# A change to a kernel

A Trainium2 kernel in Tile for eight cores. Each change is traced through the code before it is run; then its result is given, and at the end why.

## The inputs

From the reference program:

~~~python
D_MODEL = 2048
BATCH = 1
SEQ = 512
DEPTH = 2
CONV_CH = 1024
CONV_GROUPS = 8
CONV_K = 31
MLA_HEADS = 8
QK_NOPE = 128
QK_ROPE = 64
V_HEAD = 128
Q_RANK = 512
KV_RANK = 512
ROPE_BASE = 10000.0
Q_BLOCK = 128
MLA_WIDTH = MLA_HEADS * V_HEAD
HGRN_HEADS = 16
HGRN_EXPAND = 128
HGRN_FDIM = HGRN_HEADS * HGRN_EXPAND
HGRN_HEAD_V = D_MODEL // HGRN_HEADS
HGRN_CHUNK = 64
EPS = 1e-6
N_EVEN = (DEPTH + 1) // 2
N_ODD = DEPTH // 2
EVEN_MIX = CONV_CH + MLA_WIDTH
EVEN_IN = 3 * CONV_CH + Q_RANK + KV_RANK + QK_ROPE + MLA_WIDTH
ODD_IN = 2 * HGRN_FDIM + 2 * D_MODEL
kernel_name = "hybrid_conv_mla_hgrn2_gated"
_drawn_inputs = setup_float32
def setup_float32(seed: int = 0) -> dict:
    key = jax.random.key(0)
    ks = jax.random.split(key, 18)
    def nrm(k, shape, scale):
        return jax.random.normal(k, shape, jnp.float32) * scale
    def gain(k, shape):
        return 1.0 + 0.02 * jax.random.normal(k, shape, jnp.float32)
    return {
        "x": nrm(ks[0], (BATCH, SEQ, D_MODEL), 1.0),
        "ev_norm_g": gain(ks[1], (N_EVEN, D_MODEL)),
        "ev_w_in": nrm(ks[2], (N_EVEN, D_MODEL, EVEN_IN), D_MODEL ** -0.5),
        "conv_w": nrm(ks[3], (N_EVEN, CONV_K, CONV_CH), CONV_K ** -0.5),
        "conv_b": nrm(ks[4], (N_EVEN, CONV_CH), 0.02),
        "conv_ln_g": gain(ks[5], (N_EVEN, CONV_CH)),
        "conv_ln_b": nrm(ks[6], (N_EVEN, CONV_CH), 0.02),
        "mla_q_norm_g": gain(ks[7], (N_EVEN, Q_RANK)),
        "mla_w_uq": nrm(ks[8], (N_EVEN, Q_RANK, MLA_HEADS, QK_NOPE + QK_ROPE), Q_RANK ** -0.5),
        "mla_kv_norm_g": gain(ks[9], (N_EVEN, KV_RANK)),
        "mla_w_ukv": nrm(ks[10], (N_EVEN, KV_RANK, MLA_HEADS, QK_NOPE + V_HEAD), KV_RANK ** -0.5),
        "ev_w_out": nrm(ks[11], (N_EVEN, EVEN_MIX, D_MODEL), EVEN_MIX ** -0.5),
        "od_norm_g": gain(ks[12], (N_ODD, D_MODEL)),
        "od_w_in": nrm(ks[13], (N_ODD, D_MODEL, ODD_IN), D_MODEL ** -0.5),
        "hgrn_lb_logits": nrm(ks[14], (DEPTH, HGRN_FDIM), 0.5),
        "hgrn_norm_g": gain(ks[15], (N_ODD, HGRN_HEAD_V)),
        "od_w_out": nrm(ks[16], (N_ODD, D_MODEL, D_MODEL), D_MODEL ** -0.5),
        "final_norm_g": gain(ks[17], (D_MODEL,)),
    }
def setup_float32(seed=0):
    import zlib
    import numpy as np
    out = dict(_drawn_inputs(seed))
    spreads = {}
    factors = {'ev_norm_g': 4.98,
     'conv_b': 12.136,
     'conv_ln_g': 27.148,
     'conv_ln_b': 27.199,
     'mla_q_norm_g': 8.0,
     'mla_kv_norm_g': 8.0,
     'od_norm_g': 8.511,
     'hgrn_norm_g': 37.979,
     'final_norm_g': 7.983}
    for name, (base, spread) in spreads.items():
        noise = np.random.default_rng([zlib.crc32(name.encode()), seed]).standard_normal(out[name].shape)
        drawn = base * np.exp(spread * noise) if base else spread * noise
        out[name] = __import__('jax').numpy.asarray(drawn.astype(out[name].dtype))
    for name, factor in factors.items():
        out[name] = (out[name] * factor).astype(out[name].dtype)
    return out
def setup_inputs():
    return {k: jnp.asarray(v).astype(jnp.bfloat16) for k, v in setup_float32(0).items()}
~~~

## The kernel

This version passes the check below. Parts that the changes do not touch are left out, as marked.

~~~python
from contextlib import ExitStack
import numpy as np
from concourse import mybir
import concourse.bass as bass
F32 = mybir.dt.float32
BF = mybir.dt.bfloat16
U16 = mybir.dt.uint16
F16 = mybir.dt.float16
ALU = mybir.AluOpType
ACT = mybir.ActivationFunctionType
AX = mybir.AxisListType
R8 = ("core_a", "core_b", "hbm")
# ... lines 13 to 28 left out
def _consts():
# ... lines 30 to 35 left out
    bfc = np.concatenate([ident, neg, dup], axis=1)
    inv = 1.0 / (10000.0 ** (np.arange(0, 64, 2, dtype=np.float32) / np.float32(64)))
    ang = np.arange(512, dtype=np.float32)[None, :] * inv.astype(np.float32)[:, None]
    cs = np.concatenate([np.cos(ang), np.cos(ang), -np.sin(ang), np.sin(ang)], axis=0)
    pair = (p[:, None] // 2 == p[None, :] // 2).astype(np.float32)
    perm = (p[None, :] == (p[:, None] % 2) * 64 + p[:, None] // 2).astype(np.float32)
    own = []
    for r in range(8):
        own += [cs[:, r * 64:(r + 1) * 64], np.tile(np.arange(8)[None, :] == r, (128, 1))]
    f32c = np.concatenate([cs, pair] + own, axis=1).astype(np.float32)
    f16c = np.concatenate([ident, ones, center, perm], axis=1)
    s, t = p[:, None], p[None, :]
    masks = [(s == t)]
    for h in (1, 2, 4, 8, 16):
        masks.append((s // (2 * h) == t // (2 * h)) & ((s // h) % 2 == 0) & ((t // h) % 2 == 1))
    mk = np.concatenate([m.astype(np.float32) for m in masks], axis=1)
    return bfc, f32c, f16c, mk
def kernel(tc, ins, outs):
    nc = tc.nc
    V, S, G, T = nc.vector, nc.scalar, nc.gpsimd, nc.tensor
    bfc_np, f32c_np, f16c_np, mk_np = _consts()
    import ml_dtypes
    bfc_d = nc.inline_tensor(bfc_np.astype(ml_dtypes.bfloat16), name="bfc_d")
    f32c_d = nc.inline_tensor(f32c_np.astype(np.float32), name="f32c_d")
    f16c_d = nc.inline_tensor(f16c_np.astype(np.float16), name="f16c_d")
    mk_d = nc.inline_tensor(mk_np.astype(np.uint16), name="mk_d")
    x = ins["x"][0]
    out = outs[0][0]
    W_in = ins["ev_w_in"][0]
    W_od = ins["od_w_in"][0]
    pid = nc.sync.partition_id()
    with tc.sbuf_pool(name="pp", bufs=1) as P, tc.psum_pool(name="ps", bufs=1) as PS, ExitStack() as es:
        es1 = ExitStack()
        P1 = es1.enter_context(tc.sbuf_pool(name="p1", bufs=1))
        K = es1.enter_context(tc.sbuf_pool(name="k1", bufs=2))
        def pmm(name="mm"):
            return PS.tile([128, 512], F32, name=name, tag="mm", bufs=6)
        def ptp(name="tp", dt=BF):
            return PS.tile([128, 512 if dt == F32 else 1024], dt, name=name, tag="tp", bufs=2)
        mhalf = P.tile([128, 1], F32, name="mhalf")
        G.memset(mhalf[:], -0.5)
        def rpow(ap):
            G.tensor_tensor(ap, ap, mhalf[:].to_broadcast(list(ap.shape)), op=ALU.pow)
        turn = [0]
        def bcast(src, mine, name):
            turn[0] += 1
            with tc.collective(replica_groups=GROUP, shared_outs=[src[:]], sems=1, stream=turn[0]) as cc:
                inc = cc.remote_dma_broadcast_einops(src[:], mine[:], remote_sem=cc.sems[0], repeat="R p f -> S p R f")
                cc.wait_inc(cc.sems[0], inc, acquire=[src[:]])
        bfc = P.tile([128, 384], BF, name="bfc")
        f32c = P.tile([128, 512], F32, name="f32c")
        dupf = P.tile([128, 128], F32, name="dupf")
        f16c = P.tile([128, 512], F16, name="f16c")
        ident, neg, dup = (bfc[:, i * 128:(i + 1) * 128] for i in range(3))
        cs = f32c[:]
        identh, onesh, centerh, permh = (f16c[:, i * 128:(i + 1) * 128] for i in range(4))
        rows = P1.tile([128, 128], BF, name="rows")
        rowg = P1.tile([16, 128], BF, name="rowg")
        xh = P1.tile([128, 1024], BF, name="xh")
        wA = [P1.tile([128, 16, 128], BF, name=f"wA{i}") for i in range(5)]
        def loadA(i, off):
            nc.sync.dma_start(out=wA[i][:], in_=W_in[:, bass.ds(pid * 128 + off, 128)].rearrange("(k p) c -> p k c", p=128))
        nc.sync.dma_start(out=xh[:], in_=x[bass.ds(pid * 64, 64), :].rearrange("t (h c) -> (t h) c", h=2))
        nc.scalar.dma_start(out=dupf[:], in_=f32c_d[:, 512:640])
        nc.scalar.dma_start(out=f16c[:], in_=f16c_d[:])
        nc.scalar.dma_start(out=rowg[:], in_=ins["ev_norm_g"][:, :].rearrange("o (k c) -> (o k) c", c=128))
        nc.scalar.dma_start(out=bfc[:], in_=bfc_d[:])
        csx = P1.tile([128, 72], F32, name="csx")
        def loadA_part(i, off, p0, p1):
            for h in range(2):
                nc.sync.dma_start(out=wA[i][:, h * 8 + 2 * p0:h * 8 + 2 * p1, :],
                                  in_=W_in[bass.ds(h * 1024 + p0 * 256, (p1 - p0) * 256), bass.ds(pid * 128 + off, 128)].rearrange("(k p) c -> p k c", p=128))
        loadA(0, 3072)
        loadA_part(1, 0, 0, 2)
        nc.sync.dma_start(out=csx[:], in_=f32c_d[:, bass.ds(pid * 72 + 640, 72)])
        man = ExitStack()
        ET = mybir.EngineType
        man.enter_context(tc.manual_schedule(engines={ET.PE, ET.Activation, ET.DVE, ET.SP}))
        kbs = [[P.tile([128, 512], BF, name=f"kbs{h}{i}") for i in range(7)] for h in range(2)]
        qbs = [[P.tile([128, 512], BF, name=f"qbs{h}{i}") for i in range(7)] for h in range(2)]
# ... lines 116 to 124 stand in the diff
            (38, 4, ins["mla_kv_norm_g"][:, :].rearrange("o (k c) -> (o k) c", c=128)),
            (31, 1, ins["conv_b"][:, :]),
            (32, 1, ins["conv_ln_g"][:, :]),
            (33, 1, ins["conv_ln_b"][:, :]),
        ]
        for n_, (o, n, src) in enumerate(vec_src):
            nc.scalar.dma_start(out=rows[o:o + n, :], in_=src)
        rowb = P1.tile([7, 128], BF, name="rowb")
        vec_srcb = [
            (0, 2, ins["od_norm_g"][:, :].rearrange("o (k c) -> (o k) c", c=128)),
            (2, 4, ins["hgrn_lb_logits"][:, :].rearrange("l (k c) -> (l k) c", c=128)),
# ... lines 136 to 143 stand in the diff
        V.tensor_scalar(dg0[:], permh, ss0[:, 1:2], None, op0=ALU.mult)
        vpg = ptp("vpg")
        T.transpose(vpg[:, 0:16], rowg[:], ident[0:16, 0:16])
        g_ev = P.tile([128, 16], F32, name="g_ev")
        V.tensor_copy(g_ev[:], vpg[:, 0:16])
        mineH = [P1.tile([128, 256], F16, name=f"mineH{p}") for p in range(4)]
        evH = [P1.tile([128, 8, 256], F16, name=f"evH{p}") for p in range(4)]
        hps = [pmm(f"hps{b}") for b in range(4)]
        for j in range(8):
            T.matmul(hps[j // 2][:, (j % 2) * 128:(j % 2 + 1) * 128], lhsT=xh[:, j * 128:(j + 1) * 128], rhs=dg0[:], start=True, stop=True)
        for p in range(4):
            V.tensor_tensor(
                mineH[p][:].rearrange("p (j h t) -> p j h t", j=2, h=2),
                hps[p][:, 0:256].rearrange("p (j h t) -> p j h t", j=2, h=2),
                g_ev[:].rearrange("p (h j) -> p j h", h=2)[:, 2 * p:2 * p + 2, :].unsqueeze(3).to_broadcast([128, 2, 2, 64]), op=ALU.mult)
        warm = ptp("warm", F32)
        for _ in range(5):
            T.matmul(warm[:], lhsT=xh[:, 0:128], rhs=xh[:, 0:512], start=True, stop=True)
        with tc.collective(replica_groups=GROUP, shared_outs=[e[:] for e in evH], sems=4, stream="h") as cc:
            incs = [cc.remote_dma_broadcast_einops(evH[p][:], mineH[p][:], remote_sem=cc.sems[p], repeat="R p f -> S p R f") for p in range(4)]
            for p in range(4):
                cc.wait_inc(cc.sems[p], incs[p], acquire=[evH[p][:]])
        V.tensor_copy(wA[1][0:1, 4, 0:1], mineH[3][0:1, 0:1])
        V.tensor_copy(wA[1][0:1, 12, 0:1], mineH[3][0:1, 0:1])
        loadA_part(1, 0, 2, 4)
        for n_, (o, n, src) in enumerate(vec_srcb):
            nc.sync.dma_start(out=rowb[o:o + n, :], in_=src)
        loadA(2, 1024)
        wkp = P1.tile([128, 16, 64], BF, name="wkp")
        nc.sync.dma_start(out=wkp[:], in_=W_in[:, 4096:4160].rearrange("(k p) c -> p k c", p=128))
        loadA(4, 2048)
        wuq = P1.tile([128, 4, 192], BF, name="wuq")
        nc.sync.dma_start(out=wuq[:], in_=ins["mla_w_uq"][0, :, 0, :].rearrange("(k p) c -> p k c", p=128))
        wukv = P1.tile([128, 4, 256], BF, name="wukv")
        nc.sync.dma_start(out=wukv[:], in_=ins["mla_w_ukv"][0, :, 0, :].rearrange("(k p) c -> p k c", p=128))
        nc.sync.dma_start(out=f32c[:], in_=f32c_d[:, 0:512])
        xr = P.tile([128, 4, 256], BF, name="xr")
        wo1 = P.tile([128, 16, 256], BF, name="wo1")
        mk = P.tile([128, 6, 128], U16, name="mk")
        wB = [P.tile([128, 16, 256], BF, name=f"wB{i}") for i in range(4)]
        def srcB(off):
            return W_od[:, bass.ds(pid * 256 + off, 256)].rearrange("(k p) c -> p k c", p=128)
        def paced(first, after, dst, src):
            V.tensor_copy(first, after)
            nc.sync.dma_start(out=dst, in_=src)
        KORD = [(p, jj, h) for p in range(4) for jj in range(2) for h in range(2)]
        def kidx(p, jj, h):
            return h * 8 + 2 * p + jj
        def put_ss(dst, src, n):
            V.tensor_copy(dst[:, 0:n], src)
            V.tensor_tensor(dst[:, n:2 * n], src, dst[:, 0:n], op=ALU.subtract)
        def get_ss(dst, src):
            V.tensor_reduce(dst, src.rearrange("p r (c b) -> p b r c", c=2), axis=AX.XY, op=ALU.add)
        for t_ in kbs[0] + qbs[0] + kbs[1] + qbs[1] + Adiag:
            V.tensor_copy(t_[0:1, 0:1], mineH[3][0:1, 0:1])
            G.memset(t_[:], 0.0)
        def gemmA(i, part=range(16), ps=None):
            ps = ps or pmm(f"psA{i}")
            for n_ in part:
                p, jj, h = KORD[n_]
                T.matmul(ps[:].rearrange("p (r t) -> p r t", r=8), lhsT=wA[i][:, kidx(p, jj, h), :],
                         rhs=evH[p][:, :, (jj * 2 + h) * 64:(jj * 2 + h + 1) * 64], start=(n_ == 0), stop=(n_ == 15))
            return ps
        LW = 512 + 64 + 8
        mineL = P1.tile([128, LW], F16, name="mineL")
        ps = gemmA(0, range(12))
        vps = ptp("vps")
        T.transpose(vps[:, 0:42], rows[0:42, :], ident[0:42, 0:42])
        vec = P.tile([128, 64], F32, name="vec")
        V.tensor_copy(vec[:, 0:42], vps[:, 0:42])
        NT = 21
        cwh = P.tile([128, 31], F32, name="cwh")
        cw, cb, lng, lnb = vec[:, 0:31], vec[:, 31:32], vec[:, 32:33], vec[:, 33:34]
        g_od, ghn = vec[:, 42:44], vec[:, 48:49]
        gl = P.tile([128, 9], F32, name="gl")
        V.tensor_tensor(gl[:, 1:9], vec[:, 34:42], csx[:, 64:72], op=ALU.mult)
        V.tensor_reduce(gl[:, 0:1], gl[:, 1:9], axis=AX.X, op=ALU.add)
        gemmA(0, range(12, 16), ps)
        sqL = K.tile([128, 512], BF, name="sqL", bufs=1)
        S.activation(sqL[:], ps[:], ACT.Square)
# ... lines 224 to 255 left out
        @op("Mpk")
# ... lines 257 to 260 left out
        @op("Mvpb")
# ... lines 262 to 264 left out
        @op("Mkp0")
        def _():
            V.tensor_tensor(kp0[:], D["pk"][:, 0:64], csx[:, 0:64], op=ALU.mult)
        @op("Mdupm")
        def _():
            T.matmul(pss[:, 64:128], lhsT=dup, rhs=kp0[:], start=True, stop=True)
        @op("MmLc")
# ... lines 272 to 274 left out
        @op("MpcA")
# ... lines 276 to 282 left out
        @op("Mtg")
        def _():
            D["tg"] = K.tile([128, 512], F32, name="tg", tag="tg", bufs=1)
            S.activation(D["tg"][:], ps_g[:], ACT.Tanh, scale=0.5)
        @op("Mu")
        def _():
            V.scalar_tensor_tensor(u[:, 32:544], D["tg"][:], 1.0, ps_v[:], op0=ALU.add, op1=ALU.mult)
        @op("MdgA")
# ... lines 291 to 294 left out
        def tapD(j):
            @op(f"Mtap{j - NT}")
            def _():
# ... lines 298 to 300 left out
                else:
                    V.scalar_tensor_tensor(acc[:], us, cwh[:, j:j + 1], acc[:], op0=ALU.mult, op1=ALU.add)
        for j in range(NT, 31):
            tapD(j)
        @op("Mconv")
# ... lines 306 to 309 left out
        yb = K.tile([128, 512], F16, name="yb", bufs=1)
        @op("Myb")
        def _():
            V.scalar_tensor_tensor(yb[:], D["y"][:], cb, acc[:], op0=ALU.add, op1=ALU.add)
        @op("Mvc")
        def _():
            V.tensor_copy(vec[:, 42:49], D["vpb"][:, 0:7])
        @op("Mlb1")
        def _():
            V.tensor_tensor(der[:, 36:38], vec[:, 44:46], vec[:, 46:48], op=ALU.subtract)
        @op("Mlb2")
        def _():
            S.activation(der[:, 38:40], der[:, 36:38], ACT.Tanh, scale=0.5)
        @op("Mlb3")
        def _():
            V.tensor_scalar(lbm1, der[:, 38:40], 1.0, -0.5, op0=ALU.add, op1=ALU.mult)
            V.tensor_scalar(oml, der[:, 38:40], 1.0, 0.5, op0=ALU.add, op1=ALU.mult)
        saz = P1.tile([128, 512], F32, name="saz")
        @op("Maz0")
        def _():
            D["z"] = gemmA(4, range(2))
        @op("Maz1")
        def _():
            gemmA(4, range(2, 16), D["z"])
        @op("Mtzz")
        def _():
            D["tz"] = K.tile([128, 512], F32, name="tz", bufs=1)
            S.activation(D["tz"][:], D["z"][:], ACT.Tanh, scale=0.5)
        @op("Msaz")
        def _():
            V.scalar_tensor_tensor(saz[:], D["tz"][:], 1.0, D["z"][:], op0=ALU.add, op1=ALU.mult)
        @op("Mpc0")
# ... lines 342 to 345 left out
        @op("Mpc1")
# ... lines 347 to 350 left out
        ln_sb = K.tile([128, 512], F16, name="ln_sb", bufs=1)
        ln_ss = K.tile([128, 8], F32, name="ln_ss", bufs=1)
        @op("Msq")
        def _():
            jk = K.tile([128, 128], BF, name="ln_jk", bufs=1)
            for c in range(4):
                S.activation(jk[:], D["c"][c // 2][:, (c % 2) * 128:(c % 2 + 1) * 128], ACT.Square, accum_out=ln_ss[:, c:c + 1])
            G.tensor_scalar(ln_ss[:, 4:8], ln_ss[:, 0:4], 1.0 / 128, EPS, op0=ALU.mult, op1=ALU.add)
            rpow(ln_ss[:, 4:8])
        @op("Mlsb")
# ... lines 361 to 363 left out
        @op("Mdgl")
        def _():
            D["ldg"] = []
            for c in range(4):
                dg = K.tile([128, 128], F16, name="dgl", bufs=4)
                V.tensor_scalar(dg[:], identh, ln_ss[:, 4 + c:5 + c], None, op0=ALU.mult)
                D["ldg"].append(dg)
        @op("Mlnn")
# ... lines 372 to 375 left out
        y2 = K.tile([128, 512], F32, name="y2", bufs=1)
        ty = K.tile([128, 512], F32, name="ty", bufs=1)
        mineA = P1.tile([128, 512], BF, name="mineA")
        evA = P.tile([128, 8, 512], BF, name="evA")
        @op("My2")
        def _():
            S.activation(y2[:], D["yn"][:], ACT.Identity, scale=der[:, 40:41], bias=der[:, 41:42])
        @op("Mty")
        def _():
            S.activation(ty[:], D["yn"][:], ACT.Tanh, scale=lng2, bias=lnb2)
        @op("Ms1")
        def _():
            D["s1"] = K.tile([128, 512], F32, name="s1", tag="tg", bufs=1)
            V.tensor_tensor(D["s1"][:], y2[:], saz[:], op=ALU.mult)
        @op("MmA")
        def _():
            V.scalar_tensor_tensor(mineA[:], ty[:], 1.0, D["s1"][:], op0=ALU.add, op1=ALU.mult)
# ... lines 393 to 403 left out
        @op("Mwrot")
# ... lines 405 to 408 left out
        @op("Mssl")
        def _():
            get_ss(ssl[:, 1, :], evL[:, 4:8, 576:584])
            get_ss(ssl[:, 0, :], evL[:, 0:4, 576:584])
            G.tensor_scalar(rk[:], ssl[:, 1, :], 1.0 / 512, EPS, op0=ALU.mult, op1=ALU.add)
            rpow(rk[:])
            G.tensor_scalar(rq[:], ssl[:, 0, :], 192.0 / 512, 192 * EPS, op0=ALU.mult, op1=ALU.add)
            rpow(rq[:])
        @op("MkpT")
        def _():
            V.tensor_copy(kpT[:].rearrange("p (r t) -> p r t", r=8), evL[:, :, 512:576])
        @op("Mdgk")
        def _():
            D["dgk"] = []
            for b in range(4):
                dg = K.tile([128, 128], F16, name="dgk", bufs=4)
                V.tensor_scalar(dg[:], identh, rk[:, b:b + 1], None, op0=ALU.mult)
                D["dgk"].append(dg)
        @op("Mrkps")
# ... lines 428 to 431 left out
        @op("Mrkbc")
# ... lines 433 to 439 left out
        @op("MkTp")
        def _():
            D["kTp"] = projT(lambda k: wukv[:, k, 0:128], 4)
        @op("MkT")
        def _():
            V.tensor_tensor(kT[:], D["kTp"][:], rkb[:], op=ALU.mult)
        @op("Mpq")
        def _():
            D["pq"] = projT(lambda k: wuq[:, k, 0:128], 0)
        @op("MqT")
        def _():
            S.copy(qT[:], D["pq"][:])
        @op("Mpqp")
        def _():
            D["pqp"] = projT(lambda k: wrot[:, k, :], 0)
        @op("MqpT")
        def _():
            V.tensor_tensor(qpT[:], D["pqp"][:], cs, op=ALU.mult)
        @op("Mpsv")
# ... lines 459 to 463 left out
        @op("MvM")
        def _():
            for i in range(4):
                S.activation(vM[:, i, :], D["psv"][:, i * 128:(i + 1) * 128], ACT.Copy, scale=rk[:, i:i + 1])
# ... lines 468 to 470 left out
        mxs = [K.tile([128, 4], F32, name=f"mx{i}", bufs=1) for i in range(4)]
        pes = [K.tile([128, 512], F16, name=f"pe{i}", bufs=1) for i in range(4)]
        pTs = {}
        def attn(i):
# ... lines 475 to 484 left out
            def _():
                V.reduce_max(mx[:, 0:1], D["sc", i][:, 0:n], axis=AX.X)
                V.tensor_scalar(mx[:, 1:2], mx[:, 0:1], rq[:, i:i + 1], -1.0, op0=ALU.mult, op1=ALU.mult)
            @op(f"Me{i}")
            def _():
                S.activation(pe[:, 0:n], D["sc", i][:, 0:n], ACT.Exp, scale=rq[:, i:i + 1], bias=mx[:, 1:2], accum_out=mx[:, 2:3])
# ... lines 491 to 500 left out
            def _():
                pTs[i] = K.tile([128, n], F16, name=f"pT{i}", bufs=1)
# ... lines 503 to 510 left out
        for i in range(4):
            attn(i)
        def bz(a):
            cols = slice(a * 256, (a + 1) * 256)
            def mm(part):
                for n_ in part:
                    p, jj, h = KORD[n_]
                    T.matmul(D["bz", a][:, 0:256].rearrange("p (r t) -> p r t", r=4), lhsT=wA[3][:, kidx(p, jj, h), :],
                             rhs=evH[p][:, 4 * a:4 * a + 4, (jj * 2 + h) * 64:(jj * 2 + h + 1) * 64], start=(n_ == 0), stop=(n_ == 15))
            @op(f"Mbz{a}a")
            def _():
                D["bz", a] = pmm(f"ps_bz{a}")
                mm(range(8))
            @op(f"Mbz{a}b")
            def _():
                mm(range(8, 16))
            @op(f"Mtz{a}")
            def _():
                D["tb", a] = K.tile([128, 256], F32, name=f"tb{a}", bufs=1)
                S.activation(D["tb", a][:], D["bz", a][:, 0:256], ACT.Tanh, scale=0.5)
            @op(f"Msbz{a}")
            def _():
                V.scalar_tensor_tensor(sbz[:, cols], D["tb", a][:], 1.0, D["bz", a][:, 0:256], op0=ALU.add, op1=ALU.mult)
            @op(f"MmB{a}")
            def _():
                V.scalar_tensor_tensor(mineB[a][:], D["o", a][:, 0:256], 0.5, sbz[:, cols], op0=ALU.mult, op1=ALU.mult)
                bcast(evB[a], mineB[a], f"evB{a}")
        bz(0)
        bz(1)
        dum = P.tile([128, 2], F32, name="dum")
        @op("MdumA")
        def _():
            S.activation(dum[:, 0:1], ty[:, 0:1], ACT.Sigmoid, scale=0.0)
        m1 = [[P.tile([128, 256 + 4 * m], BF, name=f"m1_{h}{m}") for m in range(2)] for h in range(2)]
        sq1 = [P.tile([128, 512], BF, name=f"sq1{h}") for h in range(2)]
        px = {}
        def xhalf(h):
            def mm(m, ks):
                for k in ks:
                    rhs = evA[:, k, h * 256:(h + 1) * 256] if k < 8 else evB[h][:, k - 8, :]
                    T.matmul(px[h, m][:, 0:256], lhsT=wo1[:, k, m * 128:(m + 1) * 128], rhs=rhs, start=False, stop=(k == 15), skip_group_check=True)
            def group(m):
                @op(f"Mxr{h}{m}")
                def _():
                    px[h, m] = pmm(f"ps_x{m}")
                    for b in range(2):
                        T.matmul(px[h, m][:, b * 128:(b + 1) * 128], lhsT=xr[:, h * 2 + b, m * 128:(m + 1) * 128], rhs=ident, start=(b == 0), stop=False, skip_group_check=True)
                @op(f"Mlo{h}{m}")
                def _():
                    mm(m, range(8))
                @op(f"Mhi{h}{m}")
                def _():
                    mm(m, range(8, 16))
                @op(f"Mxm{h}{m}")
                def _():
                    V.tensor_scalar(m1[h][m][:, 0:256], px[h, m][:, 0:256], g_od[:, m:m + 1], None, op0=ALU.mult)
                @op(f"Mxq{h}{m}")
                def _():
                    S.activation(sq1[h][:, m * 256:(m + 1) * 256], px[h, m][:, 0:256], ACT.Square)
            group(0)
            group(1)
            @op(f"Mss{h}")
            def _():
                D["ss", h] = ps = pmm("pss1")
                for b in range(2):
                    for m in range(2):
                        T.matmul(ps[:, b:b + 1], lhsT=sq1[h][:, m * 256 + b * 128:m * 256 + (b + 1) * 128], rhs=onesh[:, 0:1], start=(m == 0), stop=(m == 1))
            @op(f"Mpss{h}")
            def _():
                put_ss(m1[h][1][:, 256:260], D["ss", h][:, 0:2], 2)
            for m in range(2):
                ops[f"Mex{h}{m}"] = lambda m=m: bcast(ev1[h][m], m1[h][m], f"ev1_{h}{m}")
            @op(f"Mkeep{h}")
            def _():
                for m in range(2):
                    S.copy(x1b[h][:, m * 256:(m + 1) * 256], px[h, m][:, 0:256])
# ... lines 587 to 607 stand in the diff
            ops.pop(n_)()
        man.close()
        es1.close()
        PP = P
        P = es.enter_context(tc.sbuf_pool(name="p2", bufs=1, reuse_waits="tile"))
        K = es.enter_context(tc.sbuf_pool(name="k2", bufs=2, reuse_waits="tile"))
        man.enter_context(tc.manual_schedule(engines={ET.PE, ET.Activation, ET.DVE, ET.SP}))
        x1b = [P.tile([128, 512], BF, name=f"x1b{h}") for h in range(2)]
        ev1 = [[P.tile([128, 8, 256 + 4 * m], BF, name=f"ev1_{h}{m}") for m in range(2)] for h in range(2)]
        def v4(ap, d):
            return ap.rearrange("p (n d) -> p n d", d=d)
        def hv(ap):
            return ap.rearrange("p (a t) -> p a t", a=2)
        wo2 = P.tile([128, 16, 256], BF, name="wo2")
        gfin = P.tile([128, 256], BF, name="gfin")
        vtok = P.tile([128, 4, 256], BF, name="vtok")
        A128 = [P.tile([128, 256], BF, name=f"A128_{h}") for h in range(2)]
        A256 = P.tile([128, 2, 2, 256], BF, name="A256")
        K256 = P.tile([128, 512], BF, name="K256")
        Q256 = P.tile([128, 512], BF, name="Q256")
        st = [dict(), dict()]
        @op("Wlate")
        def _():
            paced(wB[2][0:1, 0, 0:1], m1[1][1][0:1, 259:260], wB[2][:], srcB(4096))
            nc.sync.dma_start(out=wB[3][:], in_=srcB(6144))
            nc.sync.dma_start(out=wo2[:], in_=ins["od_w_out"][0].rearrange("(k p) c -> p k c", p=128))
            nc.sync.dma_start(out=gfin[:], in_=ins["final_norm_g"][:].partition_broadcast(128))
        def rb2(h):
            return st[h]["rb"][:].unsqueeze(1).to_broadcast([128, 2, 256])
        def dbl(buf, w, right, mul):
            b = v4(buf, 2 * w)
            sl = slice(w, 2 * w) if right else slice(0, w)
            V.tensor_tensor(b[:, :, sl], b[:, :, sl], mul.unsqueeze(2).to_broadcast([128, 512 // (2 * w), w]), op=ALU.mult)
        epst = P.tile([128, 1], F32, name="epst")
        G.memset(epst[:], EPS)
        m2 = [P.tile([128, 256], BF, name=f"m2_{i}") for i in range(4)]
        ev2 = [PP.tile([128, 8, 256], BF, name=f"ev2_{i}", tag=f"evB{i}") for i in range(2)]
        ev2 += [P.tile([128, 8, 256], BF, name=f"ev2_{i}") for i in range(2, 4)]
        def half(h):
            d = st[h]
            lv = lambda w: w.bit_length() - 2
            @op(f"st{h}")
            def _():
                ssx = P.tile([128, 2], F32, name=f"ssx{h}")
                get_ss(ssx[:], ev1[h][1][:, :, 256:260])
                d["r"] = r = P.tile([128, 2], F32, name=f"r1_{h}")
                G.tensor_scalar(r[:], ssx[:], 1.0 / 2048, EPS, op0=ALU.mult, op1=ALU.add)
                rpow(r[:])
                d["ep"] = P.tile([128, 2], F32, name=f"ep{h}")
                G.tensor_scalar(d["ep"][:], ssx[:], EPS / 2048, EPS * EPS, op0=ALU.mult, op1=ALU.add)
            @op(f"dg{h}")
            def _():
                d["dgs"] = []
                for b in range(2):
                    dg = K.tile([128, 128], F16, name="dg", bufs=4)
                    V.tensor_scalar(dg[:], identh, d["r"][:, b:b + 1], None, op0=ALU.mult)
                    d["dgs"].append(dg)
            @op(f"row{h}")
            def _():
                d["rps"] = pmm("r_ps")
                for b in range(2):
                    T.matmul(d["rps"][:, b * 128:(b + 1) * 128], lhsT=onesh, rhs=d["dgs"][b][:], start=True, stop=True)
            @op(f"rb{h}")
            def _():
                d["rb"] = P.tile([128, 256], F32, name=f"r1_bc{h}")
                S.copy(d["rb"][:], d["rps"][:, 0:256])
            def gemmB(c, sec):
                @op(f"{c}{h}a")
                def _():
                    d[c] = pmm(f"psB{sec}")
                    mm(0)
                @op(f"{c}{h}b")
                def _():
                    mm(1)
                def mm(m):
                    for hd in range(2):
# ... lines 684 to 689 left out
            def _():
                d["xf"] = K.tile([128, 512], F32, name="xf", bufs=1)
                V.tensor_tensor(hv(d["xf"][:]), hv(d["f"][:]), rb2(h), op=ALU.mult)
            @op(f"kg{h}")
            def _():
                d["KG"] = K.tile([128, 512], F32, name="KG", bufs=2)
                S.activation(d["KG"][:], d["xf"][:], ACT.Sigmoid, scale=-1.0)
            @op(f"f1{h}")
            def _():
                f1 = K.tile([128, 512], F32, name="f1", bufs=2)
                for hd in range(2):
                    S.activation(f1[:, hd * 256:(hd + 1) * 256], d["KG"][:, hd * 256:(hd + 1) * 256], ACT.Identity, scale=lbm1[:, hd:hd + 1], bias=1.0)
                d["tot"] = {1: f1}
            @op(f"kl{h}")
            def _():
                d["kl"] = K.tile([128, 512], BF, name="kl0", bufs=2)
                S.copy(d["kl"][:], d["KG"][:])
            @op(f"QF{h}")
            def _():
                d["QF"] = K.tile([128, 512], F32, name="QF", bufs=2)
# ... lines 710 to 713 left out
            def _():
                d["ql1"] = K.tile([128, 512], BF, name="ql1", bufs=2)
                S.copy(d["ql1"][:], d["QF"][:])
            @op(f"ql0{h}")
            def _():
                d["ql0"] = K.tile([128, 512], BF, name="ql0", bufs=2)
                for hd in range(2):
                    cols = slice(hd * 256, (hd + 1) * 256)
                    S.activation(d["ql0"][:, cols], d["q"][:, cols], ACT.Copy, scale=oml[:, hd:hd + 1])
            def tots(w):
                return d["tot"][w][:].rearrange("p (n d) -> p n d", d=2)
            def levels(w):
                @op(f"t{h}_{w}")
                def _():
                    tv = tots(w // 2)
                    d["tot"][w] = K.tile([128, 512 // w], F32, name=f"tot{w}", bufs=2)
                    V.tensor_tensor(d["tot"][w][:], tv[:, :, 0], tv[:, :, 1], op=ALU.mult)
                @op(f"K{h}_{w}")
                def _():
                    dbl(d["KG"][:], w // 2, False, tots(w // 2)[:, :, 1])
                @op(f"kb{h}_{w}")
                def _():
                    if w == 256:
                        S.copy(K256[:], d["KG"][:])
                    else:
                        S.copy(v4(kbs[h][lv(w)][:], 2 * w)[:, :, 0:w], v4(d["KG"][:], 2 * w)[:, :, 0:w])
                @op(f"Q{h}_{w}")
                def _():
                    dbl(d["QF"][:], w // 2, True, tots(w // 2)[:, :, 0])
                @op(f"qb{h}_{w}")
                def _():
                    if w == 256:
                        S.copy(Q256[:], d["QF"][:])
                    else:
                        S.copy(v4(qbs[h][lv(w)][:], 2 * w)[:, :, w:2 * w], v4(d["QF"][:], 2 * w)[:, :, w:2 * w])
            for w in (2, 4, 8, 16, 32, 64, 128, 256):
                levels(w)
            def tiles(w):
                @op(f"L{h}_{w}")
                def _():
                    kl = d["kl"] if w < 2 else kbs[h][lv(w)]
                    ql = d[f"ql{w}"] if w < 2 else qbs[h][lv(w)]
                    d["L", w] = ps = pmm("ps_A")
                    for c in range(4):
                        if w == 64:
                            T.matmul(ps[0:64, c * 64:(c + 1) * 64], lhsT=kl[:, c * 128:c * 128 + 64], rhs=ql[:, c * 128 + 64:(c + 1) * 128], start=True, stop=True)
                        else:
                            T.matmul(ps[:, c * 128:(c + 1) * 128], lhsT=kl[:, c * 128:(c + 1) * 128], rhs=ql[:, c * 128:(c + 1) * 128], start=True, stop=True)
                @op(f"T{h}_{w}")
                def _():
                    A4, p4 = v4(Adiag[h][:], 128), v4(d["L", w][:], 128)
                    if w <= 16:
                        V.copy_predicated(A4, mk[:, w.bit_length(), :].unsqueeze(1).to_broadcast([128, 4, 128]), p4)
                    elif w == 64:
                        S.copy(A4[0:64, :, 64:128], d["L", w][0:64, 0:256].rearrange("p (c t) -> p c t", c=4))
                    else:
                        for o in range(0, 128, 2 * w):
                            S.copy(A4[o:o + w, :, o + w:o + 2 * w], p4[o:o + w, :, o + w:o + 2 * w])
            for w in (0, 1, 2, 4, 8, 16, 32, 64):
                tiles(w)
            @op(f"L{h}_128")
            def _():
                d["L128"] = pmm("ps_A128")
                for hd in range(2):
                    T.matmul(d["L128"][:, hd * 128:(hd + 1) * 128], lhsT=kbs[h][6][:, hd * 256:hd * 256 + 128], rhs=qbs[h][6][:, hd * 256 + 128:hd * 256 + 256], start=True, stop=True)
            @op(f"T{h}_128")
            def _():
                S.copy(A128[h][:], d["L128"][:, 0:256])
            def blocks(b):
                i = h * 2 + b
                @op(f"i{h}{b}")
                def _():
                    d["i", b] = ps = pmm("ps_i")
                    for m in range(2):
                        for r in range(8):
                            T.matmul(ps[:, 0:256], lhsT=ev1[h][m][:, r, b * 128:(b + 1) * 128], rhs=wB[2][:, r * 2 + m, :],
                                     start=(m == 0 and r == 0), stop=(m == 1 and r == 7))
                @op(f"v{h}{b}")
                def _():
                    S.activation(vtok[:, i, :], d["i", b][:, 0:256], ACT.Copy, scale=d["r"][:, b:b + 1])
                @op(f"g{h}{b}")
                def _():
                    d["g", b] = ps = pmm("ps_g")
                    for m in range(2):
                        for r in range(8):
                            T.matmul(ps[:, 0:256], lhsT=ev1[h][m][:, r, b * 128:(b + 1) * 128], rhs=wB[3][:, r * 2 + m, :],
                                     start=(m == 0 and r == 0), stop=(m == 1 and r == 7))
                @op(f"sg{h}{b}")
                def _():
                    d["sg", b] = K.tile([128, 256], F32, name="sg1", bufs=1)
                    S.activation(d["sg", b][:], d["g", b][:, 0:256], ACT.Sigmoid, scale=d["r"][:, b:b + 1])
                @op(f"gt{h}{b}")
                def _():
                    d["gt", b] = K.tile([128, 256], F32, name="gate", bufs=4)
                    V.scalar_tensor_tensor(d["gt", b][:], d["g", b][:, 0:256], d["r"][:, b:b + 1], d["sg", b][:], op0=ALU.mult, op1=ALU.mult)
                @op(f"o{h}{b}")
                def _():
                    d["o", b] = ps = pmm("ps_oh")
                    for hd in range(2):
                        vs = slice(hd * 128, (hd + 1) * 128)
                        terms = []
                        if h == 1:
                            for s_ in range(2):
                                terms.append((A256[:, hd, s_, b * 128:(b + 1) * 128], vtok[:, s_, vs]))
                        if b == 1:
                            terms.append((A128[h][:, hd * 128:(hd + 1) * 128], vtok[:, h * 2, vs]))
                        terms.append((Adiag[h][:, hd * 256 + b * 128:hd * 256 + (b + 1) * 128], vtok[:, i, vs]))
                        for n_, (l_, r_) in enumerate(terms):
                            T.matmul(ps[:, vs], lhsT=l_, rhs=r_, start=(n_ == 0), stop=(n_ == len(terms) - 1))
                @op(f"s{h}{b}")
                def _():
                    d["so", b] = so = K.tile([128, 4], F32, name="so", bufs=4)
                    jk = K.tile([128, 128], BF, name="jo", bufs=2)
                    for hd in range(2):
                        S.activation(jk[:], d["o", b][:, hd * 128:(hd + 1) * 128], ACT.Square, accum_out=so[:, hd:hd + 1])
                    G.tensor_scalar(so[:, 2:4], so[:, 0:2], 1.0 / 128, d["ep"][:, b:b + 1], op0=ALU.mult, op1=ALU.add)
                    rpow(so[:, 2:4])
                @op(f"on{h}{b}")
                def _():
                    d["on", b] = on = K.tile([128, 256], BF, name="on", bufs=4)
                    for hd in range(2):
                        vs = slice(hd * 128, (hd + 1) * 128)
                        V.scalar_tensor_tensor(on[:, vs], d["o", b][:, vs], d["so", b][:, 2 + hd:3 + hd], d["gt", b][:, vs], op0=ALU.mult, op1=ALU.mult)
                @op(f"tr{h}{b}")
                def _():
                    d["tr", b] = tp = ptp("tpo")
                    for hd in range(2):
                        T.transpose(tp[:, hd * 128:(hd + 1) * 128], d["on", b][:, hd * 128:(hd + 1) * 128], ident)
                @op(f"m{h}{b}")
                def _():
                    V.tensor_scalar(m2[i][:], d["tr", b][:, 0:256], ghn, None, op0=ALU.mult)
                    bcast(ev2[i], m2[i], f"ev2_{i}")
            blocks(0)
            blocks(1)
        half(0)
        half(1)
        def far(hd):
            @op(f"L256{hd}")
            def _():
                st[0]["L256", hd] = ps = pmm("ps_A256")
                for s_ in range(2):
                    T.matmul(ps[:, s_ * 256:(s_ + 1) * 256], lhsT=K256[:, hd * 256 + s_ * 128:hd * 256 + (s_ + 1) * 128], rhs=Q256[:, hd * 256:(hd + 1) * 256], start=True, stop=True)
            @op(f"A256{hd}")
            def _():
                S.copy(A256[:, hd, :, :], st[0]["L256", hd][:].rearrange("p (s t) -> p s t", s=2))
        far(0)
        far(1)
        FW = 256 + 2
        def final(i):
            h, b = i // 2, i % 2
            d = st[h]
            @op(f"p{i}")
            def _():
                d["p", b] = ps = pmm("ps_f")
                for m in range(2):
                    T.matmul(ps[:, m * 128:(m + 1) * 128], lhsT=x1b[h][:, m * 256 + b * 128:m * 256 + (b + 1) * 128], rhs=ident, start=(m == 0), stop=False, skip_group_check=True)
                for k in range(16):
                    T.matmul(ps[:, 0:256], lhsT=ev2[i][:, k // 2, (k % 2) * 128:(k % 2 + 1) * 128], rhs=wo2[:, k, :], start=False, stop=(k == 15), skip_group_check=True)
            @op(f"jf{i}")
            def _():
                jf = K.tile([128, 256], BF, name="jf")
                d["sf", b] = K.tile([128, 1], F32, name="sf", bufs=4)
                S.activation(jf[:], d["p", b][:, 0:256], ACT.Square, accum_out=d["sf", b][:])
            @op(f"mf{i}")
            def _():
                d["mf", b] = P.tile([128, FW], BF, name=f"mf{i}")
                V.tensor_tensor(d["mf", b][:, 0:256], d["p", b][:, 0:256], gfin[:], op=ALU.mult)
            @op(f"ms{i}")
            def _():
                put_ss(d["mf", b][:, 256:258], d["sf", b][:], 1)
                d["ef", b] = P.tile([128, 8, FW], BF, name=f"ef{i}")
                bcast(d["ef", b], d["mf", b], f"ef{i}")
            @op(f"fa{i}")
            def _():
                d["rf", b] = K.tile([128, 2], F32, name="rf", bufs=4)
                get_ss(d["rf", b][:, 0:1], d["ef", b][:, :, 256:258])
            @op(f"fb{i}")
            def _():
                rf = d["rf", b]
                S.activation(rf[:, 1:2], rf[:, 0:1], ACT.Sqrt, scale=1.0 / 2048, bias=epst[:])
            @op(f"fc{i}")
            def _():
                rf = d["rf", b]
                V.reciprocal(rf[:, 0:1], rf[:, 1:2])
                of = K.tile([128, 8, 256], BF, name="of", bufs=2)
# ... lines 899 to 902 left out
        @op("dumS")
        def _():
            S.activation(dum[:, 1:2], st[1]["gt", 1][:, 0:1], ACT.Sqrt, scale=0.0, bias=epst[:])
# ... lines 906 to 908 left out
~~~

## The check

Each version is built for the chip and then run in the instruction-level simulator with its race detector on. The run must end, and the outputs must be finite and agree with the reference within bounds. A version can fail by a data race, a semaphore race, a deadlock, NaN or inf, wrong values, a read of memory that it has not written, or a refusal by the build. The simulator fills memory that was never written with NaN and refuses most reads of bytes that still belong to an earlier tile. Tile gives a tile its slot at its first write; tiles of one tag take their slots in the order in which the code first writes them, while other ready work may be reordered; a deadlock over slots is found when the kernel is built.

## Change 1, to the kernel above

~~~diff
--- before.py
+++ after.py
@@ -116,9 +116,9 @@
         Adiag = [P.tile([128, 512], BF, name=f"Adiag{h}") for h in range(2)]
         ss0 = P.tile([128, 4], F32, name="ss0")
         junk = P1.tile([128, 1024], BF, name="junk")
-        S.activation(junk[:, 0:512], xh[:, 0:512], ACT.Square, accum_out=ss0[:, 0:1])
-        V.tensor_tensor(junk[:, 512:1024], xh[:, 512:1024], xh[:, 512:1024], op=ALU.mult)
-        V.tensor_reduce(ss0[:, 2:3], junk[:, 512:1024], axis=AX.X, op=ALU.add)
+        S.activation(junk[:, 0:768], xh[:, 0:768], ACT.Square, accum_out=ss0[:, 0:1])
+        V.tensor_tensor(junk[:, 768:1024], xh[:, 768:1024], xh[:, 768:1024], op=ALU.mult)
+        V.tensor_reduce(ss0[:, 2:3], junk[:, 768:1024], axis=AX.X, op=ALU.add)
         vec_src = [
             (0, 31, ins["conv_w"][0]),
             (34, 4, ins["mla_q_norm_g"][:, :].rearrange("o (k c) -> (o k) c", c=128)),
@@ -136,8 +136,8 @@
             (6, 1, ins["hgrn_norm_g"][:, :]),
         ]
         pst = pmm("pst")
-        T.matmul(pst[:, 0:1], lhsT=dupf[:], rhs=ss0[:, 0:1], start=True, stop=False)
-        T.matmul(pst[:, 0:1], lhsT=dupf[:], rhs=ss0[:, 2:3], start=False, stop=True)
+        T.matmul(pst[:, 0:1], lhsT=dupf[:], rhs=ss0[:, 2:3], start=True, stop=False)
+        T.matmul(pst[:, 0:1], lhsT=dupf[:], rhs=ss0[:, 0:1], start=False, stop=True)
         V.tensor_scalar(ss0[:, 1:2], pst[:, 0:1], 1.0 / 2048, EPS, op0=ALU.mult, op1=ALU.add)
         rpow(ss0[:, 1:2])
         dg0 = P1.tile([128, 128], F16, name="dg0")
@@ -587,21 +587,21 @@
         xhalf(0)
         xhalf(1)
         order = """
-            Mpk MdgA Mtg Mvpb Maz0 Mu Mkp0 Mdupm MmLc MpcA Mconv Mwrot Mtap0 Mvc Mtap1 Mlb1 Mtap2 Mlb2 Mtap3 Mlb3 Mtap4 Mtap5 Mtap6
-            Maz1 Mtap7 Mtap8 Mtap9 Myb Mpc0 Mpc1 Mtzz Msq Mssl Mpq Msaz Mlsb Mpqp MqT Mdgk MkTp MqpT Mdgl Mrkps Mrkbc Mlnn MkpT Mpsv
-            My2 MkT Msc3 Mty Ms1 Msc1 MvM Msc0 MmA Mbz0a Mmx0 Mmx3 Me0 Mbz0b Msn0 Me3 Msc2 Mmx1 Mpt0 Mbz1a Mmx2 MpT0 Me1 Me2 Mbz1b
-            Msn1 Msn3 Mtz0 Mpt1 Msbz0 Mpv0 Mxr01 Mtz1 Mlo01 MpT1 Msbz1 MdumA Msn2 Mpv1 Mpt3 MmB0 Mpt2 Mxr00 MpT3 Mlo00 MpT2 Mpv2
-            Mpv3 Mxr11 Mlo11 MmB1 @switch Mhi00 Mhi01 Mxm00 Mex00 Mxq00 Mhi11 Mxq01 Mxm01 Mss0 Mxr10 Mkeep0 Mlo10 Mpss0 Mex01 Mxq11
-            Mxm11 f0a st0 f0b dg0 row0 Mhi10 rb0 xf0 q0a Mxm10 Mex10 kg0 f10 kl0 t0_2 q0b Mxq10 t0_4 Mkeep1 t0_8 K0_2 t0_16 kb0_2
-            t0_32 t0_64 K0_4 Mss1 q1a QF0 kb0_4 t0_128 K0_8 ql10 Mpss1 Mex11 Wlate ql00 Q0_2 f1a qb0_2 kb0_8 Q0_4 K0_16 qb0_4 kb0_16
-            Q0_8 st1 f1b K0_32 qb0_8 kb0_32 Q0_16 qb0_16 dg1 K0_64 Q0_32 row1 kb0_64 q1b qb0_32 K0_128 rb1 kb0_128 xf1 Q0_64 kg1 i00
-            f11 kl1 QF1 qb0_64 i01 t1_2 ql11 K1_2 ql01 Q1_2 t1_4 qb1_2 t1_8 kb1_2 Q1_4 L1_1 v00 t1_16 i10 qb1_4 T1_1 v01 Q1_8 t1_32
-            K1_4 qb1_8 Q0_128 kb1_4 Q1_16 qb0_128 L1_0 K1_8 g11 qb1_16 T1_0 kb1_8 v10 K1_16 Q1_32 kb1_16 t1_64 qb1_32 t1_128 K1_32
-            L1_8 Q1_64 sg11 L1_16 T1_8 L0_128 qb1_64 L0_8 T0_128 g00 T1_16 kb1_32 Q1_128 K0_256 qb1_128 gt11 kb0_256 K1_64 L1_4
-            Q1_256 kb1_64 g10 T1_4 qb1_256 sg00 K1_128 kb1_128 gt00 T0_8 L2560 sg10 L1_2 L1_32 A2560 T1_2 L0_16 L2561 T0_16 L0_1
-            T1_32 L1_64 A2561 L0_0 T0_1 L0_64 T1_64 L0_32 T0_0 o10 gt10 L0_2 s10 L0_4 T0_2 i11 T0_4 T0_32 on10 T0_64 o00 tr10 L1_128
-            s00 g01 m10 v11 T1_128 on00 o11 sg01 tr00 s11 p2 m00 gt01 dumS on11 tr11 mf2 jf2 o01 m11 p0 s01 ms2 on01 jf0 mf0 tr01 p3
-            m01 ms0 fa2 fb2 fc2 jf3 mf3 p1 ms3 fa0 fb0 fc0 jf1 mf1 ms1 fa3 fb3 fc3 fa1 fb1 fc1
+            Mwrot Mpk Mtg Maz0 Mkp0 MdgA Mdupm Maz1 MmLc MpcA Mu Mtap0 Mtap1 Mtap2 Mtap3 Mconv Mtzz Mtap4 Mtap5 Mssl Mtap6 Mtap7
+            Mtap8 Mtap9 Msaz Mpqp Myb MkpT Mpc0 MqpT Mpc1 Mvpb Msq Mpq Mvc Mlb1 Mdgk Mpsv Mlb2 MqT Mlb3 Mlsb Mrkps MkTp Mrkbc Mdgl
+            MvM Mlnn MkT Mbz0a My2 Msc0 Msc2 Mty Ms1 Msc1 Mmx0 Mbz0b MmA Me0 Mmx2 Mbz1a Mtz0 Msn0 Me2 Mmx1 Mpt0 Mbz1b MpT0 Msn2 Me1
+            Msbz0 Mpt2 Mpv0 Mtz1 Msn1 Msc3 MpT2 Msbz1 Mpt1 Mpv2 MpT1 Mxr00 Mxr01 Mmx3 Mpv1 Mlo01 MmB0 Me3 Mlo00 Msn3 MdumA Mxr10
+            Mpt3 Mlo10 MpT3 Mpv3 Mhi01 MmB1 @switch Mhi00 Mxq01 Mxm01 Mxr11 Mlo11 Mxm00 Mex00 Mxq00 Mhi11 Mkeep0 Mss0 Mhi10 Mxq11
+            Mpss0 Mex01 Mxm11 f0a Mxm10 Mex10 Mxq10 Mkeep1 st0 f0b dg0 row0 q0a rb0 xf0 kg0 Mss1 kl0 q0b Mpss1 Mex11 Wlate f10 t0_2
+            K0_2 f1a QF0 kb0_2 K0_4 st1 t0_4 kb0_4 t0_8 ql00 K0_8 f1b t0_16 kb0_8 t0_32 dg1 ql10 t0_64 K0_16 Q0_2 kb0_16 t0_128
+            qb0_2 K0_32 row1 L0_0 rb1 i01 kb0_32 T0_0 K0_64 xf1 kb0_64 K0_128 L0_2 Q0_4 kb0_128 q1a qb0_4 v01 Q0_8 kg1 T0_2 qb0_8
+            f11 Q0_16 q1b kl1 t1_2 qb0_16 t1_4 Q0_32 t1_8 qb0_32 t1_16 L0_8 QF1 L0_4 g00 T0_4 ql01 K1_2 ql11 Q0_64 T0_8 qb0_64 L1_0
+            Q1_2 sg00 L1_1 Q0_128 g11 qb1_2 T1_1 qb0_128 kb1_2 Q1_4 K1_4 qb1_4 T1_0 kb1_4 L1_2 Q1_8 sg11 L1_4 T1_2 L0_128 qb1_8
+            L0_16 T0_128 i00 Q1_16 gt11 qb1_16 T0_16 Q1_32 K0_256 qb1_32 L0_1 T1_4 kb0_256 i10 T0_1 v00 K1_8 t1_32 kb1_8 Q1_64 t1_64
+            qb1_64 L0_64 t1_128 K1_16 L0_32 T0_64 i11 Q1_128 kb1_16 T0_32 K1_32 qb1_128 gt00 v10 Q1_256 kb1_32 K1_64 o01 v11 o00
+            L1_16 s00 L1_8 g10 kb1_64 T1_8 qb1_256 K1_128 kb1_128 on00 s01 T1_16 L2561 sg10 L2560 L1_64 tr00 L1_32 T1_64 m00 g01
+            gt10 T1_32 A2560 A2561 o10 sg01 L1_128 T1_128 gt01 s10 o11 on01 s11 tr01 p0 m01 dumS on10 on11 tr10 tr11 jf0 m10 mf0 p1
+            ms0 m11 p2 mf1 jf1 ms1 fa0 fb0 mf2 jf2 p3 ms2 fc0 fa1 fb1 mf3 jf3 fa2 ms3 fb2 fc1 fc2 fa3 fb3 fc3
         """.split()
         cut = order.index("@switch")
         for n_ in order[:cut]:
~~~

### Trace

1. The hunks.
- Hunk 1 moves the split of the sum of squares from column 512 to 768. It touches `junk`, `xh`, `ss0[:, 0:1]` and `ss0[:, 2:3]`.
- Hunk 2 swaps the two matmuls into `pst[:, 0:1]` (tag "mm").
- Hunk 3 permutes `order`. It touches tags "mm" (6 slots) and "tp" (2), "tg", "sg1" and "xf" (1 each), the in-place buffers `KG` and `QF`, and `K256`, `Q256`, `vec`. The cut at `@switch` also moves: `Mxr10`, `Mlo10` and `Mhi01` go before it, and `Mxr11`, `Mlo11` go after it.

2. Hunks 1 and 2. Columns 0:768 and 768:1024 cover `xh` exactly once, and the two `junk` ranges are disjoint. The first matmul issued still has `start=True` and the second `stop=True`. Both `ss0` columns are written before either matmul, so the sum is unchanged.

3. Does the cut break a name? `Mkeep0` writes `x1b` and `Mex..` writes `ev1`, both defined after the cut, and all of these ops stay after it. `Mxr11` and `Mlo11` read `xr`, `wo1`, `evA` and `ident`, all from pool "pp", which outlives `es1.close()`. `Mhi01` reads `evB[0]`, sent in `MmB0`, which comes earlier. `Mhi10` and `Mhi11` follow `MmB1`.

4. Phase-1 data order.
- `Mvpb`, `Mvc`, `Mlb1`, `Mlb2`, `Mlb3` keep their order. `vec[:, 42:49]` is first used by `Mxm01`, and `lbm1`/`oml` by `f10`/`QF0`, all later.
- Taps 0..9 precede `Myb`, which follows `Mconv`.
- `Mssl` precedes `Mdgk` and `MvM`; `Mrkbc` and `MkTp` precede `MkT`; `MkpT`, `MqpT`, `MqT` and `MkT` precede `Msc0`.
- Tag "tg": `Mu` reads the first tile long before `Ms1` writes the second.
- Each i runs sc, mx, e, sn, pt, pT, pv. `MmB0` follows `Mpv0`, `Mpv1` and `Msbz0`; `MmB1` follows `Mpv2`, `Mpv3` and `Msbz1`.
- The bodies of `Mwrot` (now first), `Mpk`, `MpcA` and `MdgA` are left out. `Mwrot` follows the `wuq` load in program order.

5. Do the "mm" slots suffice in phase 1? The allocations inside `Mpc*`, `Mrkps`, `Mlnn` and `attn` are left out, so their counts are inferred from the `D[...]` keys.
- After `MkT`, only `yn` is live. bz0, sc0 and sc2 bring the count to 4; `Mty` frees `yn`; sc1 and bz1 give 5, less sc0 at `Me0`, so 4.
- `Me2`, `Me1` and `Msbz0` free three, leaving bz1.
- o0, sc3 and o1 give 4, and `Msbz1` frees bz1, so 3. `Mxr00` and `Mxr01` give 5.
- `MmB0` and `Me3` free two, so 3. `Mxr10` gives 4 and `MmB1` leaves 3.
- `Mxr11` gives 4. `Mkeep0` frees two before `Mss0`. With `f0a` the count is 3 after `Mpss0`, and `Mkeep1` frees px10 and px11.
The peak is 5 of 6.

6. The "mm" slots in phase 2, live tiles by hand.
- f0, row0, q0: `rb0` and `xf0` leave q0, which `ql00` frees. ss1 is freed at `Mpss1`.
- f1, row1, L0_0: 3. `rb1` frees one, i01 makes 3, then `T0_0` and `xf1` leave i01.
- L0_2 and q1: 3. `v01` and `T0_2` leave q1.
- L0_8, L0_4, g00: 4. `T0_4`, `ql01` and `T0_8` leave g00.
- L1_0, L1_1, g11: 4. `T1_1` and `T1_0` leave 2. L1_2 and L1_4 give 4, `T1_2` leaves 3, L0_128 and L0_16 give 5, `T0_128` leaves 4, i00 gives 5.
- `gt11` and `T0_16` leave 3; L0_1 gives 4; `T1_4` leaves 3; i10 gives 4; `T0_1` and `v00` leave {g00, i10}.
- L0_64, L0_32, i11: `T0_64`, `T0_32`, `gt00` and `v10` leave {i11}.
- o01, then `v11`, o00, L1_16, L1_8, g10: 5. `T1_8`, `on00` and `T1_16` leave {o01, g10}.
- L2561, L2560, L1_64, L1_32 reach 6. `T1_64` frees one, g01 returns to 6, and `gt10`, `T1_32`, `A2560`, `A2561` leave {o01, g01}.
Does g01 wait on something behind it? It needs `T1_64` on ScalarE, which depends only on `L1_64`, earlier on TensorE. No seventh tile is ever requested.
- Tail: o10, L128, o11, p0..p3 stay at 4 or below.

7. Small tags.
- "sg1" has one slot: sg00 is written first and read by `gt00`. Yet `sg11` is issued before `gt00`: the order reads `sg00 L1_1 ... sg11 ... gt11 ... gt00`.
- The tile is `K.tile([128, 256], F32, name="sg1", bufs=1)`, and its only reader is `V.scalar_tensor_tensor(d["gt", b][:], ..., d["sg", b][:], ...)`.
- In the passing order the pairs never overlapped: sg11 gt11, sg00 gt00, sg10 gt10, sg01 gt01.
- Rechecking the new text: `L1_0 Q1_2 sg00 L1_1 Q0_128 g11` puts sg00 first, `Q1_8 sg11 L1_4` comes next, `Q1_16 gt11` after that, and `qb1_128 gt00 v10` last.

8. Following the wait. `sg11` needs the one slot, which is released only after `gt00` has read sg00. Under `manual_schedule` for Activation and DVE, `gt00` stands behind `gt11` on VectorE, and `gt11` reads the `sg11` tile. The cycle is `sg11` waits for `gt00`, `gt00` queues behind `gt11`, and `gt11` waits for `sg11`. The Trainium skill page on PSUM states that the ScalarE and VectorE queues are strict FIFO, so neither engine passes a blocked instruction.
Even if `gt00` were hoisted, nothing printed grants that under the manual order. The second link also holds: `gt00` follows `K1_16` on VectorE, and `K1_16` overwrites `KG` in place after `kb1_8` on ScalarE, which queues behind `sg11`. The name "sg1" is the same for both halves, so one tag with one slot serves all four tiles.

9. Remaining places.
- "xf" has one slot: `kg0` reads it before `xf1` writes. `sg10` follows `gt00` and `gt11`, and `sg01` follows `gt10`.
- The in-place chains keep K, kb, next K and Q, qb, next Q. `kl` precedes `K_2` and `ql1` precedes `Q_2` in both halves.
- Totals precede use: `t0_2` before `K0_4`, `t0_128` before `K0_256`, `t1_8` before `K1_16`, `t1_128` before `Q1_256`.
- All eight T0 ops and `T0_128` precede `o01`, with `v00` and `v01` done. All eight T1 ops and both `A256` ops precede `o10`; `T1_128` and `v11` precede `o11`.
- "tp": tr10 and tr11 are both live, within 2 slots. "of" has 2 slots, and each tile is released by its own store.

10. Weighing. Hunks 1 and 2 preserve the values, the data order holds, and "mm" fits at 6. The "sg1" overlap is fixed by the written order of `sg00`, `sg11`, `gt11` and `gt00`, so it arises on every schedule. A slot deadlock is found when the kernel is built, ahead of any run-time fault. The forecast is a deadlock over the single "sg1" slot.

Verdict before the run: it deadlocks (chance of passing: 6 in 100).

### Result

The version deadlocked.

~~~text
concourse.bass_interp.DeadlockException: Deadlock detected!
Tile sg1_1287 (needed by I-1288, InstActivation from kernel.py::804) is waiting for a slot of tag 'sg1' (without tag= or offset=, a tile's tag is its name) of pool 'k2' (bufs=1); all of that tag's slots are held by sg1_1247.
Tile ps_A_1330 (needed by I-1331, InstMatmult from kernel.py::761) is waiting for a slot of tag 'mm' of pool 'ps' (bufs=6); all of that tag's slots are held by ps_A128_1295, ps_A_1289, ps_A_1299, ps_g_1214, ps_g_1255, ps_i_1305.
If the tiles on a line above must be live at the same time, raise bufs= for their tag or give some of them another tag.
Core 0, ins I-1298, InstTensorCopy from kernel.py::748 deadlocked waiting for instruction I-1288, InstActivation from kernel.py::804 to start in instruction I-1298
Core 0, ins I-1304, InstTensorCopy from kernel.py::781 deadlocked waiting for instruction I-1298, InstTensorCopy from kernel.py::748 to start in instruction I-1304
Core 0, ins I-1322, InstTensorTensor from kernel.py::640 deadlocked waiting for instruction I-1298, InstTensorCopy from kernel.py::748 to complete in instruction I-1322
Core 0, ins I-1324, InstTensorScalarPtr from kernel.py::808 deadlocked waiting for instruction I-1288, InstActivation from kernel.py::804 to complete in instruction I-1324
Core 0, ins I-1324, InstTensorScalarPtr from kernel.py::808 deadlocked waiting for instruction I-1322, InstTensorTensor from kernel.py::640 to start in instruction I-1324
Core 0, ins I-1325, InstTensorCopy from kernel.py::748 deadlocked waiting for instruction I-1322, InstTensorTensor from kernel.py::640 to complete in instruction I-1325
Core 0, ins I-1325, InstTensorCopy from kernel.py::748 deadlocked waiting for instruction I-1304, InstTensorCopy from kernel.py::781 to start in instruction I-1325
Core 0, ins I-1326, InstCopyPredicated from kernel.py::766 deadlocked waiting for instruction I-1324, InstTensorScalarPtr from kernel.py::808 to start in instruction I-1326
[cut]
~~~

## Trying a fix

Steps 7 and 8 found this fault: I-1288, `sg11`, waits for `sg1_1247`, the `sg00` tile, and I-1324, `gt11`, waits for I-1288. The cut message omits `gt00`. Writing `sg00` after `gt11` restores disjoint lifetimes without more SBUF; the "mm" stall only follows.

~~~diff
--- before.py
+++ after.py
@@ -597,6 +597,6 @@
             qb0_2 K0_32 row1 L0_0 rb1 i01 kb0_32 T0_0 K0_64 xf1 kb0_64 K0_128 L0_2 Q0_4 kb0_128 q1a qb0_4 v01 Q0_8 kg1 T0_2 qb0_8
             f11 Q0_16 q1b kl1 t1_2 qb0_16 t1_4 Q0_32 t1_8 qb0_32 t1_16 L0_8 QF1 L0_4 g00 T0_4 ql01 K1_2 ql11 Q0_64 T0_8 qb0_64 L1_0
-            Q1_2 sg00 L1_1 Q0_128 g11 qb1_2 T1_1 qb0_128 kb1_2 Q1_4 K1_4 qb1_4 T1_0 kb1_4 L1_2 Q1_8 sg11 L1_4 T1_2 L0_128 qb1_8
-            L0_16 T0_128 i00 Q1_16 gt11 qb1_16 T0_16 Q1_32 K0_256 qb1_32 L0_1 T1_4 kb0_256 i10 T0_1 v00 K1_8 t1_32 kb1_8 Q1_64 t1_64
+            Q1_2 L1_1 Q0_128 g11 qb1_2 T1_1 qb0_128 kb1_2 Q1_4 K1_4 qb1_4 T1_0 kb1_4 L1_2 Q1_8 sg11 L1_4 T1_2 L0_128 qb1_8
+            L0_16 T0_128 i00 Q1_16 gt11 qb1_16 sg00 T0_16 Q1_32 K0_256 qb1_32 L0_1 T1_4 kb0_256 i10 T0_1 v00 K1_8 t1_32 kb1_8 Q1_64 t1_64
             qb1_64 L0_64 t1_128 K1_16 L0_32 T0_64 i11 Q1_128 kb1_16 T0_32 K1_32 qb1_128 gt00 v10 Q1_256 kb1_32 K1_64 o01 v11 o00
             L1_16 s00 L1_8 g10 kb1_64 T1_8 qb1_256 K1_128 kb1_128 on00 s01 T1_16 L2561 sg10 L2560 L1_64 tr00 L1_32 T1_64 m00 g01
~~~

The "sg1" tiles now run `sg11 gt11`, `sg00 gt00`, `sg10 gt10`, `sg01 gt01`, so each slot is released by a reader that depends on no later tile. The `g00` result stays in "mm" until `gt00` as before, so no count or SBUF total grows. At `g01` all six "mm" slots are taken, but `T1_64` frees one. A later fault hidden by the early stop, in the tail or in left-out bodies, remains the main risk. Chance of passing: 88 in 100.

The patched version passed the check.

The run confirms that one "sg1" slot and six "mm" slots suffice for the new order once `sg00` follows `gt11`; the patched version was not run on a chip. The patch cures the fault and keeps hunks 1 and 2 and the rest of hunk 3. It gives up issuing `sg00` early, next to `L1_1`. No run tested a hunk alone.

## Why change 1 failed

The message states the rule: without `tag=` or `offset=`, the name of a tile is its tag, so `K.tile([128, 256], F32, name="sg1", bufs=1)` gives all four sigmoid tiles one slot. The slot frees only when its sole reader, the `scalar_tensor_tensor` of `gt{h}{b}`, has run. Before the change, the manual order closed each pair before opening the next: `sg11 gt11`, `sg00 gt00`, `sg10 gt10`, `sg01 gt01`. The new order writes `sg00` first and puts `sg11` and `gt11` before `gt00`. So `sg11` waits for the slot that `gt00` must release, `gt00` stands behind `gt11` on VectorE, and `gt11` waits for `sg11`.

On a chip. The build stops while the instructions are being ordered, so no program exists and nothing reaches a chip.

The trace in hindsight. Steps 7 and 8 decided it, and the message confirms the waiter and the slot. The message shows six live "mm" tiles where step 6 has five after `i00`, because `T0_128` stands behind `sg11` on ScalarE and never frees `ps_A128`. One clause of step 4 is false: `vec[:, 42:49]` is first read by `Mlb1` (columns 44:48), not by `Mxm01`. `Mlb1` still follows `Mvc`, so the conclusion of that step stands. In step 2 the sum is unchanged only up to rounding, and step 10 repeats the claim: VectorE rounds its squares to BF in `junk` before it adds them, and columns 512:768 now go through the `accum_out` of ScalarE instead. Step 6 also says that `T1_64` depends only on `L1_64`. It stands behind `sg10` and other copies on ScalarE, and it writes part of `Adiag[1]` after the `copy_predicated` of `T1_16`; none of these needs `g01`, so the slot is still freed. Steps 4 and 5 rested on left-out bodies. The patched version keeps the new order except for the place of `sg00`, and passes, which settles those doubts and the "mm" count for the simulator. The check finds no second fault in it.

To carry over. When a manual op order is permuted, list each tag's tiles and find each first write that must take the slot of an earlier tile. No remaining access of that earlier tile may depend on that write, through data, through another slot or through its place in an engine's queue.
